# A change to a kernel

A Trainium2 kernel in Tile. Each change is traced through the code before it is run; then its result is given, and at the end why.

## The inputs

From the reference program:

~~~python
D_MODEL = 2048
BATCH = 1
SEQ = 1024
DEPTH = 1
A_HEADS = 8
A_HEAD_DIM = 128
A_WIDTH = A_HEADS * A_HEAD_DIM
CONV_WIDTH = 4
CHUNK_A = 64
B_GROUPS = 8
B_GROUP_DIM = 128
B_WIDTH = B_GROUPS * B_GROUP_DIM
CHUNK_B = 128
MIX_WIDTH = A_WIDTH + B_WIDTH
IN_SIZES = (3 * A_WIDTH, A_WIDTH, A_HEADS, A_HEADS, B_WIDTH, B_WIDTH, B_WIDTH)
IN_WIDTH = int(sum(IN_SIZES))
IN_SPLITS = tuple(int(s) for s in np.cumsum(IN_SIZES)[:-1])
EPS = 1e-6
kernel_name = "hymba_style_gdn_gmlp_hybrid"
_first_inputs = setup_inputs
_narrow_inputs = setup_inputs
~~~

The reference program's inputs, by name, type and shape:

~~~text
x: float32 [1, 1024, 2048]
norm_w: float32 [1, 2048]
w_in: float32 [1, 2048, 7184]
conv_w: float32 [1, 4, 3072]
a_log: float32 [1, 8]
dt_bias: float32 [1, 8]
head_norm_w: float32 [1, 128]
sgu_ln_w: float32 [1, 1024]
sgu_ln_b: float32 [1, 1024]
w_spatial: float32 [1, 8, 128, 128]
b_spatial: float32 [1, 8, 128]
w_out: float32 [1, 2048, 2048]
final_norm_w: float32 [2048]
~~~

## The kernel

This version passes the check below. Parts that the changes do not touch are left out, as marked.

~~~python
from contextlib import ExitStack
import concourse.bass as bass
import concourse.tile as tile
from concourse import mybir
from concourse.masks import make_identity
from concourse._compat import with_exitstack
F32 = mybir.dt.float32
F32R = mybir.dt.float32r
I32 = mybir.dt.int32
AF = mybir.ActivationFunctionType
ALU = mybir.AluOpType
AX = mybir.AxisListType
PSUM = bass.MemoryType.PSUM
DRAM = bass.MemoryType.DRAM
P = 128
DM = 2048
SEQ = 1024
T = 512
NHALF = SEQ // T
KT = DM // P
NT = T // P
H = 8
NG = 8
EPS = 1e-6
WARM = 8
@with_exitstack
def kernel_body(ctx, tc, x_tok, x_t, w_in, w_v0, w_vb, w_out, conv_w, norm_w, a_log, dt_bias,
                       hn_w, sgu_w, sgu_b, wsp_t, b_sp, fn_w, out):
    nc = tc.nc
    pool = lambda name, **kw: ctx.enter_context(tc.tile_pool(name=name, **kw))
    cst = pool("cst", bufs=1)
# ... lines 32 to 34 left out
    wk = pool("wk", bufs=2)
    sm = pool("sm", bufs=2)
    dr = pool("dr", bufs=2, space=DRAM)
    ps = pool("ps", bufs=1, space=PSUM)
    def proj_bank(name):
        return ps.tile([P, T], F32, tag="proj", bufs=3, name=name)
    def gen_bank(name):
        return ps.tile([P, T], F32, tag="gen", bufs=2, name=name)
    def bc(ap, shape):
        return ap.broadcast_to(shape)
    first = cst.tile([P, 1], F32, name="first")
    nc.vector.memset(first, 0.0)
    nc.scalar.copy(first, first)
    nw = cst.tile([P, KT], F32, name="nw")
    nc.scalar.dma_start(nw, norm_w)
    ident = cst.tile([P, P], F32, name="ident")
    make_identity(nc, ident)
    ones = cst.tile([P, P], F32, name="ones")
    nc.gpsimd.memset(ones, 1.0)
    bones = cst.tile([P, P], F32, name="bones")
    nc.gpsimd.memset(bones, 0.0)
    for c in range(2):
        nc.gpsimd.memset(bones[c * 64:(c + 1) * 64, c * 64:(c + 1) * 64], 1.0)
    tri = cst.tile([P, P], F32, name="tri")
    nc.gpsimd.affine_select(out=tri, in_=bones, compare_op=ALU.is_ge, fill=0.0, base=0,
                            pattern=[[1, P]], channel_multiplier=-1)
    up = cst.tile([P, 64], F32, name="up")
    nc.vector.tensor_copy(up[0:64, :], tri[0:64, 0:64])
    nc.vector.tensor_copy(up[64:128, :], tri[64:128, 64:128])
    cw = cst.tile([P, 24, 4], F32, name="cw")
    hnw = cst.tile([P, 1], F32, name="hnw")
    lnw = cst.tile([P, NG], F32, name="lnw")
    lnb = cst.tile([P, NG], F32, name="lnb")
    dtb = cst.tile([P, H], F32, name="dtb")
    ealog = cst.tile([P, H], F32, name="ealog")
    wmt = cst.tile([P, NG, P], F32, name="wmt")
    brow = cst.tile([P, NG, P], F32, name="brow")
    def conv_constants():
        nc.sync.dma_start(cw, conv_w)
        nc.sync.dma_start(dtb, dt_bias.partition_broadcast(P))
        nc.sync.dma_start(ealog, a_log.partition_broadcast(P))
    def late_constants():
        nc.sync.dma_start(hnw, hn_w)
        nc.sync.dma_start(lnw, sgu_w)
        nc.sync.dma_start(lnb, sgu_b)
        nc.sync.dma_start(wmt, wsp_t)
        nc.gpsimd.affine_select(out=wmt, in_=wmt, compare_op=ALU.is_ge, fill=0.0, base=0,
                                pattern=[[0, NG], [1, P]], channel_multiplier=-1)
        nc.sync.dma_start(brow, b_sp.partition_broadcast(P))
    warm = gen_bank("warm")
    for _ in range(WARM):
        nc.tensor.matmul(warm[:, 0:P], ones, ones, start=True, stop=True)
    state = cst.tile([P, H, P], F32, name="state")
    nc.gpsimd.memset(state, 0.0)
    tails = cst.tile([P, 24, 3], F32, name="tails")
    rstd = cst.tile([P, NHALF * NT], F32, name="rstd")
    tt = cst.tile([P, 2 * NT, P], F32, name="tt")
    nc.gpsimd.memset(tt, 0.0)
    mix_d = [dr.tile([2 * H, P, T], F32, name=f"mix_d{i}", bufs=1) for i in range(NHALF)]
    def rsqrt_(out_, a, shape, name):
        t_ = sm.tile(shape, F32, tag="rs_t", name=f"rst_{name}")
        m = sm.tile(shape, F32, tag="rs_m", name=f"rsm_{name}")
        nc.vector.tensor_scalar(out_.bitcast(I32), a.bitcast(I32), -0.5, 1597463007.0, op0=ALU.mult, op1=ALU.add)
        nc.vector.tensor_scalar(m, a, -0.5, None, op0=ALU.mult)
        for _ in range(3):
            nc.vector.tensor_tensor(t_, out_, out_, op=ALU.mult)
            nc.vector.tensor_tensor(t_, t_, m, op=ALU.mult)
            nc.vector.scalar_tensor_tensor(out_, t_, 1.5, out_, op0=ALU.add, op1=ALU.mult)
    def split(hi, lo, src):
        nc.scalar.copy(hi, src)
        nc.vector.tensor_tensor(lo, src, hi.bitcast(F32), op=ALU.subtract)
    xsq = {}
    def x_load(hf, k):
        tags = (("cv", 3), ("ut", 2), ("gae", 3), ("kd", 3), ("pc", 4)) + ((), (("bv", 2), ("kc", 2)))[hf == 0]
        tag, bufs = tags[k % len(tags)]
        xr = wk.tile([P, T], F32, tag=tag, bufs=bufs, name=f"xr{hf}_{k}")
        nc.sync.dma_start(xr, x_t[hf, :, k, :])
        xh = act.tile([P, T], F32R, tag="ah", name=f"xh{hf}_{k}")
        xl = act.tile([P, T], F32R, tag="al", name=f"xl{hf}_{k}")
        nc.scalar.activation(xh, xr, AF.Copy, scale=nw[:, k:k + 1])
        nc.vector.scalar_tensor_tensor(xl, xr, nw[:, k:k + 1], xh.bitcast(F32), op0=ALU.mult, op1=ALU.subtract)
        def squares():
            i = k % 2
            if k < 2:
                xsq[hf, i] = wk.tile([P, T], F32, tag="wq", bufs=2, name=f"xsq{hf}_{i}")
                nc.scalar.activation(xsq[hf, i], xr, AF.Square)
            else:
                nc.scalar.activation(xr, xr, AF.Square)
                (nc.vector, nc.gpsimd)[i].tensor_tensor(xsq[hf, i], xsq[hf, i], xr, op=ALU.add)
        return (xh, xl), squares
    def x_rstd(hf):
        nc.vector.tensor_tensor(xsq[hf, 0], xsq[hf, 0], xsq[hf, 1], op=ALU.add)
        yield W_RSTD
        sp = gen_bank(f"xs{hf}")
        for t in range(NT):
            nc.tensor.matmul(sp[:, t:t + 1], xsq[hf, 0][:, t * P:(t + 1) * P], ones[:, 0:1], start=True, stop=True)
        ms = sm.tile([P, NT], F32, tag="ms", name=f"ms{hf}")
        nc.vector.tensor_scalar(ms, sp[:, 0:NT], 1.0 / DM, EPS, op0=ALU.mult, op1=ALU.add)
        rsqrt_(rstd[:, hf * NT:(hf + 1) * NT], ms, [P, NT], f"x{hf}")
    def x_rows(hf):
        dg = wk.tile([P, NT, P], F32, tag="egr", bufs=1, name=f"dg{hf}")
        nc.vector.tensor_tensor(dg, bc(ident.unsqueeze(1), [P, NT, P]),
                                bc(rstd[:, hf * NT:(hf + 1) * NT].unsqueeze(2), [P, NT, P]), op=ALU.mult)
        rp = gen_bank(f"rp{hf}")
        nc.tensor.matmul(rp, ones, dg.rearrange("p t i -> p (t i)"), start=True, stop=True)
        rb = wk.tile([P, T], F32, tag="rb", bufs=1, name=f"rb{hf}")
        nc.scalar.copy(rb, rp)
        return rb
    def w_chunk(src, shape, name, keep=None):
        raw = wp.tile(shape, F32, tag="wr", bufs=3, name=f"wr{name}")
        nc.sync.dma_start(raw, src)
        hi, lo = keep or (wp.tile(shape, F32R, tag="wh", name=f"wh{name}"), wp.tile(shape, F32R, tag="wl", name=f"wl{name}"))
        split(hi, lo, raw)
        return hi, lo
    tasks = []
    def spawn(gen):
        n = next(gen, None)
        if n is not None:
            tasks.append([n, gen])
    def tick():
        for t_ in list(tasks):
            t_[0] -= 1
            if t_[0] <= 0:
                n = next(t_[1], None)
                if n is None:
                    tasks.remove(t_)
                else:
                    t_[0] = n
# ... lines 163 to 176 left out
    KH = 4
    V0 = 256 + 2 * H
    def w_tile(hf, ct, q):
        return w_chunk(w_in[ct, :, q * KH:(q + 1) * KH, :], [P, KH, P], f"{hf}_{ct}_{q}")
    def mm_k(acc, w, xs, k):
        hi, lo = w
        xh, xl = xs[k]
        kk, last = k % KH, k == KT - 1
        nc.tensor.matmul(acc, hi[:, kk, :], xh, start=(k == 0), stop=False)
        nc.tensor.matmul(acc, hi[:, kk, :], xl, start=False, stop=(last and lo is None))
        if lo is not None:
            nc.tensor.matmul(acc, lo[:, kk, :], xh, start=False, stop=last)
    def mm_chunk(acc, w, xs, q):
        for k in range(q * KH, (q + 1) * KH):
            mm_k(acc, w, xs, k)
            if k % 2 == 1 and k < KT - 1:
                tick()
    def project(hf, ct, xs, done):
        st = {}
        for q in range(KT // KH):
            def mm(w, q=q):
                if q == 0:
                    st["acc"] = proj_bank(f"acc{hf}_{ct}")
                mm_chunk(st["acc"], w, xs, q)
                if q == KT // KH - 1:
                    done(st["acc"])
                    tick()
            yield (lambda q=q: w_tile(hf, ct, q)), mm
    def first_tiles(hf, xs, env, done):
        accs, sqs = [], []
        for q in range(KT // 2):
            def prep(q=q):
                ks = slice(2 * q, 2 * q + 2)
                raw = wp.tile([P, 2, 2, P], F32, tag="wr", bufs=3, name=f"wrf{hf}_{q}")
                hi = wp.tile([P, 2, 2, P], F32R, tag="wh", name=f"whf{hf}_{q}")
                lo = wp.tile([P, 2, 2, P], F32R, tag="wl", name=f"wlf{hf}_{q}")
                sqs_, sqs[:] = list(sqs), []
                for i in range(2):
                    x, sq = x_load(hf, 2 * q + i)
                    xs.append(x)
                    sqs.append(sq)
                    nc.sync.dma_start(raw[:, i], w_in[(H, 0)[i], :, ks, :])
                    split(hi[:, i], lo[:, i], raw[:, i])
                vb = w_chunk(w_v0[q], [P, 2, V0], f"v0{hf}_{q}")
                for sq in sqs_ + (sqs if q == KT // 2 - 1 else []):
                    sq()
                if hf == 0 and q == 5:
                    conv_constants()
                return hi, lo, vb
            def mm(ws, q=q):
                hi, lo, (vh, vl) = ws
                if q == 0:
                    accs.extend(proj_bank(f"first{hf}_{i}") for i in range(3))
                    accs.extend(ps.tile([P, T], F32, tag="p1", bufs=2, name=f"first{hf}_{i}") for i in (3, 4))
                    accs.append(ps.tile([P, T], F32, tag="ds", bufs=1, name=f"first{hf}_5"))
# ... lines 232 to 251 left out
    def vsl(vn, t, c0, c1):
        return vn[c0 // T][:, t, c0 % T:c0 % T + c1 - c0]
    def task_gates(hf, accs, env, gt):
        ab = sm.tile([P, 2 * H, NT], F32, tag="ab", bufs=1, name=f"abv{hf}")
        for t in range(NT):
            nc.scalar.activation(ab[:, :, t], accs[t][:, 256:V0], AF.Copy, scale=rstd[:, hf * NT + t:hf * NT + t + 1])
        env["vn"] = [big.tile([P, NT, T], F32, tag="b8", name=f"vn{hf}_0")]
        env["st"] = sm.tile([P, NT, 4, 6], F32, tag="bst", bufs=1, name=f"bst{hf}")
        S8 = [P, H, NT]
        g8 = lambda nm: sm.tile(S8, F32, tag=f"g_{nm}", bufs=1, name=f"g{hf}_{nm}")
        fl = lambda ap: ap.rearrange("p h t -> p (h t)")
        beta, y, e, u, sp, d = g8("beta"), g8("y"), g8("e"), g8("u"), g8("sp"), g8("d")
# ... lines 264 to 266 left out
        nc.vector.tensor_scalar(beta, beta, 1.0, None, op0=ALU.add)
# ... lines 268 to 282 left out
        nc.vector.tensor_tensor(g, sp, bc(ealog.unsqueeze(2), S8), op=ALU.mult)
        nc.vector.tensor_scalar(g, g, -1.0, None, op0=ALU.mult)
        for t in range(NT):
            v = vsl(env["vn"], t, 0, 256)
            nc.scalar.copy(v, accs[t][:, 0:256])
            nc.vector.bn_stats(env["st"][:, t, 0, :], v)
        yield W_GATES
        gp = gen_bank(f"gp{hf}")
        gh = sm.tile([P, 2, 32], F32, tag="gh", bufs=1, name=f"gh{hf}")
        nc.vector.tensor_tensor(gh, bc(fl(g).unsqueeze(1), [P, 2, 32]), bc(bones[:, ::64].unsqueeze(2), [P, 2, 32]),
                                op=ALU.mult)
        nc.tensor.matmul(gp[:, 0:32], tri, fl(g), start=True, stop=True)
        nc.tensor.matmul(gp[:, 32:64], bones, fl(g), start=True, stop=True)
        nc.tensor.matmul(gp[:, 64:128], ones, gh.rearrange("p c k -> p (c k)"), start=True, stop=True)
        gc = sm.tile([P, 32], F32, tag="gs", bufs=1, name=f"gs{hf}")
        nc.scalar.copy(gc, gp[:, 0:32])
        eg, ekd = g8("eg"), g8("ekd")
        gam = sm.tile([P, 2, H, NT], F32, tag="gam", bufs=1, name=f"gam{hf}")
        nc.scalar.activation(fl(eg), gc, AF.Exp)
        nc.vector.tensor_tensor(fl(ekd), gp[:, 32:64], gc, op=ALU.subtract)
        nc.scalar.activation(ekd, ekd, AF.Exp)
        nc.scalar.activation(gam.rearrange("p c h t -> p c (h t)"), gp[:, 64:128].rearrange("p (c k) -> p c k", c=2), AF.Exp)
        yield 2
        gt.update(beta=beta, eg=eg, ekd=ekd, gam=gam)
        rp = gen_bank(f"gr{hf}")
        nc.tensor.transpose(out=rp[0:32, 0:P], in_=gc, identity=ident)
        nc.tensor.transpose(out=rp[0:32, P:2 * P], in_=fl(eg), identity=ident)
        rs = wk.tile([32, 2, P], F32, tag="tn", bufs=1, name=f"grs{hf}")
        nc.scalar.copy(rs, rp[0:32, 0:2 * P].rearrange("p (a c) -> p a c", a=2))
        gcd = dr.tile([2, H * NT, 64], F32, tag="gcd", name=f"gcd{hf}")
        egd = dr.tile([H, NT * P], F32, tag="egd", name=f"egd{hf}")
        nc.gpsimd.dma_start(gcd.rearrange("c a i -> a c i"), rs[:, 0, :].rearrange("p (c i) -> p c i", c=2))
        nc.gpsimd.dma_start(egd.rearrange("h (t i) -> (h t) i", i=P), rs[:, 1, :])
        em = big.tile([P, H * NT, 64], F32, tag="b8", name=f"em{hf}")
        for c in range(2):
            nc.gpsimd.dma_start(em[c * 64:(c + 1) * 64], gcd[c].partition_broadcast(64))
        yield 3
        for q in range(4):
            e4 = em[:, q * 8:(q + 1) * 8, :]
            nc.gpsimd.tensor_tensor(e4, e4, bc(gc[:, q * 8:(q + 1) * 8].unsqueeze(2), [P, 8, 64]), op=ALU.subtract)
            nc.vector.tensor_scalar(e4, e4, 0.0, None, op0=ALU.min)
            nc.scalar.activation(e4, e4, AF.Exp)
            nc.gpsimd.tensor_tensor(e4, e4, bc(up.unsqueeze(1), [P, 8, 64]), op=ALU.mult)
        gt.update(em=em, egd=egd)
    def scaled(acc, rb, name):
        a = wk.tile([P, T], F32, tag="pc", bufs=4, name=f"pc{name}")
        nc.vector.tensor_tensor(a, acc, rb, op=ALU.mult)
        return a
    def conv(hf, ct, acc, rb):
        acc = scaled(acc, rb, f"{hf}_{ct}")
        cv = wk.tile([P, T], F32, tag="cv", bufs=3, name=f"cv{hf}_{ct}")
        nc.scalar.activation(cv, acc, AF.Copy, scale=cw[:, ct, 3:4])
        for s in range(1, 4):
            w = cw[:, ct, 3 - s:4 - s]
            nc.vector.scalar_tensor_tensor(cv[:, s:], acc[:, :T - s], w, cv[:, s:], op0=ALU.mult, op1=ALU.add)
            if hf:
                nc.vector.scalar_tensor_tensor(cv[:, 0:s], tails[:, ct, 3 - s:3], w, cv[:, 0:s],
# ... lines 340 to 343 left out
    def swap(dst, src, y, name, eng, natural=False):
        yv = y if natural else y.rearrange("p (r t c) -> p t r c", t=NT, c=32)
        nc.vector.transpose(yv, src if natural else src.rearrange("p (t r c) -> p t r c", t=NT, c=32))
        d = dr.tile([4, 32, 4, P], F32, tag="swap", bufs=4, name=f"swap{name}")
        for b in range(4):
            yb = y[b * 32:(b + 1) * 32]
            if natural:
                eng.dma_start(d.rearrange("r p t (b c) -> b p t r c", c=32)[b], yb.rearrange("p (t r c) -> p t r c", t=NT, c=32))
            else:
                eng.dma_start(d[:, :, b, :].rearrange("r p f -> p r f"), yb.rearrange("p (r f) -> p r f", f=P))
        eng.dma_start(dst, d.rearrange("r p b f -> (r p) (b f)"))
        return dst if natural else dst.rearrange("p (b t c) -> p t b c", t=NT, c=32)
    def squares(z, name, bufs):
        s4 = sm.tile([P, NT], F32, tag=f"ss{bufs}", bufs=bufs, name=f"ss{name}")
        sq = wk.tile([P, 4, 32], F32, tag="sq", bufs=1, name=f"sq{name}")
        for t in range(NT):
            nc.scalar.activation(sq, z[:, t], AF.Square, accum_out=s4[:, t:t + 1])
        return s4
    W_SWO = 16
    W_SO0 = 4
    W_CONV = 7
    W_SWAP = 7
    W_SW0 = 4
    W_RSTD = 1
    RS = 4
    W_FIRST = 6
    W_DMA1 = 2
    W_DMA2 = 18
    W_GATES = 12
    W_LN = 12
    def task_k(hf, h, st, pr, acc):
        gt, hh = st["gt"], h % 2
        hd = pr["hd"][hh]
        cv, y = conv(hf, H + h, acc, st["rb"])
        k = pr["kq"][:, hh, 0, :]
        nc.scalar.activation(k, cv, AF.Silu)
        yield W_SW0
        z = swap(y, k, y, f"k{hf}_{h}", nc.sync)
        yield W_SWAP
        a = squares(z, f"k{hf}_{h}", 2)
        while "ekd" not in gt:
            yield 1
        rk = sm.tile([P, NT], F32, tag="rk", bufs=4, name=f"rk{hf}_{h}")
        cb = pr["c"][:, hh, :]
        ce = sm.tile([P, NT], F32, tag="ce", name=f"ce{hf}_{h}")
        nc.vector.tensor_scalar(a, a, EPS, None, op0=ALU.add)
        rsqrt_(ce, a, [P, NT], f"k{hf}_{h}")
        nc.vector.tensor_tensor(rk, ce, gt["beta"][:, h, :], op=ALU.mult)
        nc.vector.tensor_tensor(cb, rk, ce, op=ALU.mult)
        nc.vector.tensor_tensor(ce, cb, gt["eg"][:, h, :], op=ALU.mult)
        kc = wk.tile([P, NT, P], F32, tag="kc", name=f"kc{hf}_{h}")
        kd = wk.tile([P, NT, P], F32, tag="kd", bufs=3, name=f"kd{hf}_{h}")
        S4 = [P, NT, 4, 32]
        nc.gpsimd.tensor_tensor(kc.rearrange("p t (b c) -> p t b c", c=32), z, bc(ce.unsqueeze(2).unsqueeze(3), S4), op=ALU.mult)
        nc.vector.tensor_tensor(kd.rearrange("p t (b c) -> p t b c", c=32), z,
                                bc(gt["ekd"][:, h, :].unsqueeze(2).unsqueeze(3), S4), op=ALU.mult)
        hd.update(rk=rk, kc=kc, kd=kd)
    def task_q(hf, h, st, pr, acc):
        gt, hh = st["gt"], h % 2
        hd = pr["hd"][hh]
        cv, y = conv(hf, h, acc, st["rb"])
        kq = pr["kq"][:, hh]
        nc.scalar.activation(kq[:, 1, :], cv, AF.Silu)
        yield W_SW0
        z = swap(y, kq[:, 1, :], y, f"q{hf}_{h}", nc.sync)
        yield W_CONV + (W_FIRST if h == 0 else 0)
        while "em" not in gt or "kd" not in hd:
            yield 1
        egr = wk.tile([P, T], F32, tag="egr", bufs=1, name=f"egr{hf}_{h}")
        nc.gpsimd.dma_start(egr, gt["egd"][h, :].partition_broadcast(P))
        wq = wk.tile([P, NT, 4, 64], F32, tag="wq", bufs=2, name=f"wq{hf}_{h}")
        nc.gpsimd.tensor_tensor(wq[:, :, 1:3, :], kq[:, 1, :].rearrange("p (t c i) -> p t c i", c=2, i=64),
                                egr.rearrange("p (t c i) -> p t c i", c=2, i=64), op=ALU.mult)
        yield 1
        ga = gen_bank(f"ga{hf}_{h}").rearrange("p (t i) -> p t i", i=P)
        for t in range(NT):
            for c in range(2):
                cs = slice((2 * t + c) * 64, (2 * t + c + 1) * 64)
                nc.tensor.matmul(ga[c * 64:(c + 1) * 64, t, :], kq[:, 0, cs], kq[:, :, cs], start=True, stop=True)
        gl = wk.tile([P, NT, 64], F32, tag="gl", bufs=3, name=f"gl{hf}_{h}")
        em = gt["em"][:, h * NT:(h + 1) * NT, :]
        nc.vector.tensor_tensor(gl, ga[:, :, 0:64], em, op=ALU.mult)
        nc.sync.dma_start(pr["ld"][hh].rearrange("t p i -> p t i"), gl)
        gae = wk.tile([P, NT, P], F32, tag="gae", bufs=3, name=f"gae{hf}_{h}")
        for c in range(2):
            r = slice(c * 64, (c + 1) * 64)
            nc.gpsimd.memset(gae[r, :, (1 - c) * 64:(2 - c) * 64], 0.0)
            nc.vector.tensor_tensor(gae[r, :, r], ga[r, :, 64:128], em[r], op=ALU.mult)
        hd.update(gl=gl, gae=gae, wq=wq)
        hd["ssq"] = squares(z, f"q{hf}_{h}", 4)
        if hh == 1:
            spawn(task_pair(hf, h // 2, st, pr))
    def task_v(hf, h, st, pr, acc):
        hd = pr["hd"][h % 2]
        cv, y = conv(hf, 2 * H + h, acc, st["rb"])
        nc.scalar.activation(cv, cv, AF.Silu)
        yield W_SW0
        z = swap(y, cv, y, f"v{hf}_{h}", nc.sync)
        yield W_SWAP
        while "rk" not in hd:
            yield 1
        bv = wk.tile([P, NT, P], F32, tag="bv", name=f"bv{hf}_{h}")
        nc.gpsimd.tensor_tensor(bv.rearrange("p t (b c) -> p t b c", c=32), z, bc(hd["rk"].unsqueeze(2).unsqueeze(3), [P, NT, 4, 32]),
                                op=ALU.mult)
        hd["bv"] = bv
    def task_z(hf, h, st, pr, acc):
        acc = scaled(acc, st["rb"], f"z{hf}_{h}")
        z = wk.tile([P, T], F32, tag="z", bufs=2, name=f"z{hf}_{h}")
        nc.scalar.activation(z, acc, AF.Silu)
        pr["hd"][h % 2]["z"] = z
        return
        yield
    def task_pair(hf, p, st, pr):
        gt, heads = st["gt"], pr["hd"]
        nc.sync.dma_start(pr["cd"].rearrange("h t p -> p h t"), pr["c"])
        ld, cd, xd = pr["ld"], pr["cd"], pr["xd"]
        fs = big.tile([32, 2, 32, 32], F32, tag="b8", name=f"fs{hf}_{p}")
        lu, xu = fs[:, 0], fs[:, 1]
        cu = wk.tile([32, 32], F32, tag="cu", bufs=1, name=f"cu{hf}_{p}")
        ldv = ld.rearrange("h t (c s j) (z i) -> s z (h t c) j i", c=2, s=2, z=2)
        cdv = cd.rearrange("h t (c s j) -> s (h t c) j", c=2, s=2)
        for s in range(2):
            nc.gpsimd.dma_start(lu[s * 16:(s + 1) * 16], ldv[s, s])
            nc.gpsimd.dma_start(cu[s * 16:(s + 1) * 16], cdv[s])
        nc.gpsimd.memset(xu, 0.0)
        nc.gpsimd.memset(xu.rearrange("u i j -> u (i j)")[:, ::33], 1.0)
        tmp = wk.tile([32, 256], F32, tag="fst", bufs=1, name=f"fst{hf}_{p}")
        yield W_DMA1
        nc.vector.tensor_tensor(lu, lu, bc(cu.unsqueeze(1), [32, 32, 32]), op=ALU.mult)
        for k in range(31):
            n, m = 31 - k, k + 1
            tv = tmp[:, 0:n * m].rearrange("u (i j) -> u i j", j=m)
            nc.vector.tensor_tensor(tv, bc(lu[:, k, k + 1:].unsqueeze(2), [32, n, m]),
                                    bc(xu[:, k:k + 1, 0:m], [32, n, m]), op=ALU.mult)
            nc.vector.tensor_tensor(xu[:, k + 1:, 0:m], xu[:, k + 1:, 0:m], tv, op=ALU.subtract)
            yield 1
        xdv = xd.rearrange("h t (c s j) i -> s (h t c) (j i)", c=2, s=2)
        for s in range(2):
            nc.sync.dma_start(xdv[s], xu[s * 16:(s + 1) * 16].rearrange("u i j -> u (i j)"))
        tn = wk.tile([P, 2 * NT, 32], F32, tag="tn", bufs=1, name=f"tn{hf}_{p}")
        nc.sync.dma_start(tn, xd.rearrange("h t p i -> p (h t) i"))
        yield W_DMA2
        for q in range(0, P, 32):
            nc.vector.transpose(tt[q:q + 32, :, q:q + 32], tn[q:q + 32])
        nc.vector.tensor_scalar(pr["c"], pr["c"], -1.0, None, op0=ALU.mult)
        cv = pr["c"].rearrange("p h t -> p (h t)")
        yp = gen_bank(f"yp{hf}_{p}")[:, 0:256].rearrange("p (a i) -> p a i", i=32)
        ys = wk.tile([P, 2 * NT, 32], F32, tag="ys", bufs=1, name=f"ys{hf}_{p}")
        for c in range(2):
            a, b = c * 64, c * 64 + 32
            for u in range(2 * NT):
                nc.tensor.matmul(yp[b:b + 32, u, :], heads[u // NT]["gl"][a:a + 32, u % NT, 32:64], tn[a:a + 32, u, :],
                                 start=True, stop=True, tile_position=(a, b))
        for c in range(2):
            b = c * 64 + 32
            nc.vector.tensor_tensor(ys[b:b + 32], yp[b:b + 32], bc(cv[b:b + 32].unsqueeze(2), [32, 2 * NT, 32]),
                                    op=ALU.mult)
        yield 1
        for c in range(2):
            a, b = c * 64, c * 64 + 32
            for u in range(2 * NT):
                nc.tensor.matmul(yp[a:a + 32, u, :], ys[b:b + 32, u, :], tt[b:b + 32, u, b:b + 32],
                                 start=True, stop=True, tile_position=(b, a))
        for c in range(2):
            a, b = c * 64, c * 64 + 32
            nc.vector.tensor_copy(tt[a:a + 32, :, b:b + 32], yp[a:a + 32])
        yield 1
        while not all("bv" in hd for hd in heads):
            yield 1
        for h2, hd in enumerate(heads):
# ... lines 514 to 517 left out
                nc.tensor.matmul(upp[:, t, :], tt[:, u0 + t, :], hd["bv"][:, t, :], start=True, stop=True)
            ut = wk.tile([P, NT, P], F32, tag="ut", bufs=2, name=f"ut{nm}")
            nc.scalar.copy(ut, upp)
            wpp = gen_bank(f"wp{nm}").rearrange("p (t d) -> p t d", d=P)
            for t in range(NT):
                nc.tensor.matmul(wpp[:, t, :], hd["kc"][:, t, :], tt[:, u0 + t, :], start=True, stop=True)
            nc.vector.tensor_copy(hd["wq"][:, :, 0::3, :], wpp.rearrange("p t (c i) -> p t c i", i=64))
            hd["ut"] = ut
            hd["o"] = wk.tile([P, NT, P], F32, tag="o", bufs=2, name=f"o{nm}")
            yield 1
        def read(h2, n):
            t, c, hd = n // 2, n % 2, heads[h2]
            ra = slice(c * 64, (c + 1) * 64)
            pp = ps.tile([P, P], F32, tag="p1", bufs=2, name=f"p1_{hf}_{p}_{h2}_{n}")
            nc.tensor.matmul(pp, hd["wq"].rearrange("p t a i -> p t (a i)")[:, t, c * P:(c + 1) * P], state[:, 2 * p + h2, :],
                   start=True, stop=True)
            nc.vector.tensor_tensor(hd["ut"][ra, t, :], hd["ut"][ra, t, :], pp[ra, :], op=ALU.subtract)
            nc.scalar.copy(hd["o"][ra, t, :], pp[(1 - c) * 64:(2 - c) * 64, :])
        def write(h2, n):
            t, c, hd = n // 2, n % 2, heads[h2]
            ra = slice(c * 64, (c + 1) * 64)
            S, v = state[:, 2 * p + h2, :], hd["ut"][ra, t, :]
            ds = ps.tile([P, P], F32, tag="ds", bufs=1, name=f"ds_{hf}_{p}_{h2}_{n}")
            nc.tensor.matmul(ds, hd["kd"][ra, t, :], v, start=True, stop=True)
            nc.vector.scalar_tensor_tensor(S, S, gt["gam"][:, c, 2 * p + h2, t:t + 1], ds, op0=ALU.mult, op1=ALU.add)
        read(0, 0)
        yield 1
# ... lines 545 to 552 left out
        for h2, hd in enumerate(heads):
# ... lines 554 to 556 left out
                nc.tensor.matmul(at[:, t, :], hd["gae"][:, t, :], hd["ut"][:, t, :], start=True, stop=True)
            nc.vector.tensor_tensor(o, o, at, op=ALU.add)
            so = sm.tile([P, NT], F32, tag="so", name=f"so{nm}")
            ro = sm.tile([P, NT], F32, tag="ro", name=f"ro{nm}")
            for t in range(NT):
                sq = wk.tile([P, P], F32, tag="sq", bufs=1, name=f"so{nm}_{t}")
# ... lines 563 to 569 left out
            y = hd["ut"].rearrange("p t d -> p (t d)")
            hd["ot"] = swap(y, o.rearrange("p t d -> p (t d)"), y, f"o{nm}", nc.gpsimd, True)
            yield 1
        yield W_SWO
        while not all("z" in hd for hd in heads):
            yield 1
        for h2, hd in enumerate(heads):
            nm = f"{hf}_{p}_{h2}"
            mx = hd["o"].rearrange("p t d -> p (t d)")
            nc.vector.scalar_tensor_tensor(mx, hd["ot"], hnw[:, 0:1], hd["z"], op0=ALU.mult, op1=ALU.mult)
            nc.sync.dma_start(mix_d[hf][2 * p + h2], mx)
    def new_pair(hf, p):
        return dict(kq=big.tile([P, 2, 2, T], F32, tag="b8", name=f"kq{hf}_{p}"),
                    c=sm.tile([P, 2, NT], F32, tag="cc", name=f"cc{hf}_{p}"),
                    ld=dr.tile([2, NT, P, 64], F32, tag="ld", name=f"ld{hf}_{p}"),
                    cd=dr.tile([2, NT, P], F32, tag="cd", name=f"cd{hf}_{p}"),
                    xd=dr.tile([2, NT, P, 32], F32, tag="xd", name=f"xd{hf}_{p}"),
                    hd=[{}, {}])
    def group_a(hf, xs, st):
        pr = [None]
        def first_done(accs):
            if hf == 0:
                late_constants()
            st["gt"] = {}
            st["rb"] = x_rows(hf)
            spawn(task_gates(hf, accs[2:6], st, st["gt"]))
            pr[0] = new_pair(hf, 0)
            spawn(task_k(hf, 0, st, pr[0], accs[0]))
            spawn(task_q(hf, 0, st, pr[0], accs[1]))
        yield from first_tiles(hf, xs, st, first_done)
        for p in range(H // 2):
            def new(p=p):
                pr[0] = new_pair(hf, p)
            jobs = [(H, task_k, 0), (0, task_q, 0), (H, task_k, 1), (0, task_q, 1), (2 * H, task_v, 0), (2 * H, task_v, 1),
                    (3 * H, task_z, 0), (3 * H, task_z, 1)]
            for ct, task, i in jobs[2 if p == 0 else 0:]:
                def done(acc, ct=ct, task=task, h=2 * p + i, first=(i == 0 and ct == H)):
                    if first:
                        new()
                    spawn(task(hf, h, st, pr[0], acc))
                yield from project(hf, ct + 2 * p + i, xs, done)
    def brow_prep():
        for q in range(2):
            rw = gen_bank(f"rw{q}")
            nc.tensor.matmul(rw, ones, wmt[:, q * 4:(q + 1) * 4, :].rearrange("p g t -> p (g t)"), start=True, stop=True)
            for g4 in range(4):
                g = q * 4 + g4
                nc.vector.scalar_tensor_tensor(brow[:, g, :], rw[:, g4 * P:(g4 + 1) * P], lnb[:, g:g + 1], brow[:, g, :],
                                               op0=ALU.mult, op1=ALU.add)
    def task_ln(hf, vn, stt, sb):
        mv = sm.tile([P, NT, 2], F32, tag="mv", name=f"mv{hf}")
        rv = sm.tile([P, NT], F32, tag="rv", name=f"rv{hf}")
        va = sm.tile([P, NT], F32, tag="va", name=f"va{hf}")
# ... lines 623 to 640 left out
    def spatial(hf, vn, sb, g):
        sp = gen_bank(f"sp{hf}_{g}").rearrange("p (t i) -> p t i", i=P)
        for t in range(NT):
            nc.tensor.matmul(sp[:, t, :], vsl(vn, t, g * P, (g + 1) * P), wmt[:, g, :], start=True, stop=True)
        s1 = wk.tile([P, NT, P], F32, tag="ut", bufs=2, name=f"s1{hf}_{g}")
        nc.vector.scalar_tensor_tensor(s1, sp, lnw[:, g:g + 1], bc(brow[:, g, :].unsqueeze(1), [P, NT, P]),
                                       op0=ALU.mult, op1=ALU.add)
        s1f = s1.rearrange("p t i -> p (t i)")
        nc.gpsimd.tensor_tensor(s1f, s1f, sb["rb"], op=ALU.mult)
        sb[g] = s1f
    def task_u(hf, g, sb, acc):
        while g not in sb:
            yield 1
        nc.vector.tensor_tensor(sb[g], sb[g], acc, op=ALU.mult)
    def task_zb(hf, g, vn, sb, acc):
        za = scaled(acc, sb["rb"], f"zb{hf}_{g}")
        z = wk.tile([P, T], F32, tag="z", bufs=2, name=f"zb{hf}_{g}")
        nc.scalar.activation(z, za, AF.Silu)
        mx = wk.tile([P, T], F32, tag="kc", bufs=2, name=f"mb{hf}_{g}")
        nc.vector.tensor_tensor(mx, sb[g], z, op=ALU.mult)
        nc.sync.dma_start(mix_d[hf][H + g], mx)
        yield 1
        if g + 2 < NG:
            spatial(hf, vn, sb, g + 2)
    def group_b(hf, xs, st):
        env, sb = {}, {}
        for blk in range(1, 4):
            for k2 in range(KT // 2):
                def mm(w, blk=blk, k2=k2):
                    hi, lo = w
                    if blk == 1 and k2 == 0:
                        sb["rb"] = st["rb"]
                        env["vn"] = st["vn"] + [big.tile([P, NT, T], F32, tag="b8", name=f"vn{hf}_1")]
# ... lines 674 to 697 left out
    def task_out(hf, cb, acc, env, ts):
        for t in ts:
            h, ss, st = env["h"][t], env["ss"][:, t, :], env["st"][:, t, :]
            xr = wk.tile([P, T], F32, tag="z", bufs=2, name=f"xres{hf}_{cb}_{t}")
# ... lines 702 to 704 left out
            sq = wk.tile([P, T], F32, tag="o", bufs=2, name=f"sqh{hf}_{cb}_{t}")
# ... lines 706 to 711 left out
            if cb == 3:
# ... lines 713 to 721 left out
                for q in (0, 2, 1, 3):
# ... lines 723 to 725 left out
                    elif q == 2:
                        nc.vector.tensor_scalar(h[:, cs], h[:, cs], y, None, op0=ALU.mult)
                    else:
                        nc.vector.scalar_tensor_tensor(h[:, cs], h[:, cs], y, env["fw"][q], op0=ALU.mult, op1=ALU.mult)
                    if len(ts) == 1:
                        nc.sync.dma_start(out[r0:r0 + P, cs], h[:, cs])
                    elif q % 2:
                        c2 = slice((q - 1) * T, (q + 1) * T)
                        nc.sync.dma_start(out[r0:r0 + P, c2], h[:, c2])
    def out_phase(hf):
        env = {"mx": [], "w": {}}
        end = hf == NHALF - 1
        spare = [("kd", 3), ("gae", 3), ("ut", 2), ("pc", 4), ("cv", 3), ("wq", 2), ("egr", 1), ("bv", 2), ("rb", 1),
                 ("kc", 2)]
        spare = [tb for tb in spare for _ in range(tb[1])]
        def keep(k):
            if k >= KT - 4 or k == 0:
                return None
            return [wk.tile([P, 1, T], F32R, tag=tag, bufs=bufs, name=f"wk{i}_{k}")
                    for i, (tag, bufs) in enumerate(spare[2 * k - 2:2 * k])]
        def prep(cb, k, late):
            if late:
                return env["w"][k]
            w = w_chunk(w_out[cb, k], [P, 1, T], f"o{hf}_{cb}_{k}", keep(k) if end and cb == 3 else None)
            env["w"][k] = w
            if cb == 0:
                mr = wk.tile([P, T], F32, tag="cv", bufs=3, name=f"mr{hf}_{k}")
                nc.scalar.dma_start(mr, mix_d[hf][k])
                mh = act.tile([P, T], F32R, tag="ah", name=f"mh{hf}_{k}")
                ml = act.tile([P, T], F32R, tag="al", name=f"ml{hf}_{k}")
                split(mh, ml, mr)
                env["mx"].append((mh, ml))
            return w
        def mm(w, cb, k, late, k1):
            hi, lo = w
            if cb == 0 and k == 0:
                env["h"] = [big.tile([P, DM], F32, tag="b8", name=f"h{hf}_{t}") for t in range(NT)]
                env["ss"] = sm.tile([P, NT, 4], F32, tag="ssh", bufs=1, name=f"ssh{hf}")
                env["st"] = sm.tile([P, NT, 5], F32, tag="sth", bufs=1, name=f"sth{hf}")
                env["fw"] = []
                for c in range(4):
                    f = wk.tile([P, T], F32, tag=("bv", "bv", "kc", "kc")[c], bufs=2, name=f"fw{hf}_{c}")
                    nc.gpsimd.dma_start(f, fn_w[c * T:(c + 1) * T].partition_broadcast(P))
                    env["fw"].append(f)
            if k == 0:
                if cb % 2 == 0:
                    acc = [proj_bank(f"oa{hf}_{cb}_{t}") for t in range(3)]
                else:
                    acc = [ps.tile([P, T], F32, tag="p1", bufs=2, name=f"oa{hf}_{cb}_{t}") for t in range(2)]
                    acc += [ps.tile([P, T], F32, tag="ds", bufs=1, name=f"oa{hf}_{cb}_2")]
                env["acc"] = acc + [gen_bank(f"oa{hf}_{cb}_3")]
            acc = env["acc"]
            mh, ml = env["mx"][k]
            ts = (NT - 1,) if late else range(NT - 1) if end and cb == 3 and k else range(NT)
            for t in ts:
                tsl = slice(t * P, (t + 1) * P)
                nc.tensor.matmul(acc[t], mh[:, tsl], hi[:, 0, :], start=(k == 0), stop=False)
                nc.tensor.matmul(acc[t], mh[:, tsl], lo[:, 0, :], start=False, stop=False)
# ... lines 784 to 786 left out
            if k == k1:
                spawn(task_out(hf, cb, acc, env, ts))
            tick()
        def chunk(cb, k, late=False, k1=KT - 1):
            return (lambda: prep(cb, k, late)), (lambda w: mm(w, cb, k, late, k1))
        for cb in range(4):
            for k in range(KT):
                yield chunk(cb, k)
        if end:
            for k in reversed(range(1, KT)):
                yield chunk(3, k, True, 1)
    def program():
        for hf in range(NHALF):
            xs, st = [], {}
            yield from group_a(hf, xs, st)
            if hf == 0:
                brow_prep()
            yield from group_b(hf, xs, st)
            yield from out_phase(hf)
# ... lines 806 to 832 left out
def kernel(**inputs):
    import concourse.bacc as bacc
    from concourse.bass_utils import run_bass_kernel_spmd
    arrays = layout(**inputs)
    nc = bacc.Bacc("TRN2", target_bir_lowering=False, num_devices=1)
    args = [nc.dram_tensor(n, a.shape, mybir.dt.from_np(a.dtype), kind="ExternalInput").ap() for n, a in arrays.items()]
    out = nc.dram_tensor("out", (SEQ, DM), F32, kind="ExternalOutput").ap()
    with tile.TileContext(nc) as tc:
        kernel_body(tc, *args, out)
    r = run_bass_kernel_spmd(nc, [arrays], core_ids=[0])
    return r.results[0]["out"].reshape(1, SEQ, DM)
~~~

## The check

Each version is built for the chip and then run in the instruction-level simulator with its race detector on. The run must end, and the outputs must be finite and agree with the reference within bounds. A version can fail by a data race, a semaphore race, a deadlock, NaN or inf, wrong values, a read of memory that it has not written, or a refusal by the build. The simulator fills memory that was never written with NaN and refuses most reads of bytes that still belong to an earlier tile. Tile gives a tile its slot at its first write; tiles of one tag take their slots in the order in which the code first writes them, while other ready work may be reordered; a deadlock over slots is found when the kernel is built.

## Change 1, to the kernel above

~~~diff
--- before.py
+++ after.py
@@ -58,9 +58,10 @@
     tri = cst.tile([P, P], F32, name="tri")
     nc.gpsimd.affine_select(out=tri, in_=bones, compare_op=ALU.is_ge, fill=0.0, base=0,
                             pattern=[[1, P]], channel_multiplier=-1)
-    up = cst.tile([P, 64], F32, name="up")
-    nc.vector.tensor_copy(up[0:64, :], tri[0:64, 0:64])
-    nc.vector.tensor_copy(up[64:128, :], tri[64:128, 64:128])
+    cap = cst.tile([P, 64], F32, name="cap")
+    for c in range(2):
+        r = slice(c * 64, (c + 1) * 64)
+        nc.vector.tensor_scalar(cap[r, :], tri[r, r], -1.0, 1e30, op0=ALU.add, op1=ALU.mult)
     cw = cst.tile([P, 24, 4], F32, name="cw")
     hnw = cst.tile([P, 1], F32, name="hnw")
     lnw = cst.tile([P, NG], F32, name="lnw")
@@ -86,6 +87,10 @@
         nc.tensor.matmul(warm[:, 0:P], ones, ones, start=True, stop=True)
     state = cst.tile([P, H, P], F32, name="state")
     nc.gpsimd.memset(state, 0.0)
+    vz = [[cst.tile([P, P], F32, name=f"vz{i}_{c}") for c in range(2)] for i in range(2)]
+    for i in range(2):
+        for c in range(2):
+            nc.gpsimd.memset(vz[i][c], 0.0)
     tails = cst.tile([P, 24, 3], F32, name="tails")
     rstd = cst.tile([P, NHALF * NT], F32, name="rstd")
     tt = cst.tile([P, 2 * NT, P], F32, name="tt")
@@ -132,7 +137,7 @@
         nc.vector.tensor_scalar(ms, sp[:, 0:NT], 1.0 / DM, EPS, op0=ALU.mult, op1=ALU.add)
         rsqrt_(rstd[:, hf * NT:(hf + 1) * NT], ms, [P, NT], f"x{hf}")
     def x_rows(hf):
-        dg = wk.tile([P, NT, P], F32, tag="egr", bufs=1, name=f"dg{hf}")
+        dg = wk.tile([P, NT, P], F32, tag="o", bufs=2, name=f"dg{hf}")
         nc.vector.tensor_tensor(dg, bc(ident.unsqueeze(1), [P, NT, P]),
                                 bc(rstd[:, hf * NT:(hf + 1) * NT].unsqueeze(2), [P, NT, P]), op=ALU.mult)
         rp = gen_bank(f"rp{hf}")
@@ -296,23 +301,22 @@
         nc.tensor.matmul(gp[:, 64:128], ones, gh.rearrange("p c k -> p (c k)"), start=True, stop=True)
         gc = sm.tile([P, 32], F32, tag="gs", bufs=1, name=f"gs{hf}")
         nc.scalar.copy(gc, gp[:, 0:32])
-        eg, ekd = g8("eg"), g8("ekd")
+        eg, egs, ekd = g8("eg"), g8("egs"), g8("ekd")
         gam = sm.tile([P, 2, H, NT], F32, tag="gam", bufs=1, name=f"gam{hf}")
         nc.scalar.activation(fl(eg), gc, AF.Exp)
+        for c in range(2):
+            nc.scalar.activation(fl(egs)[(1 - c) * 64:(2 - c) * 64], gc[c * 64:(c + 1) * 64], AF.Exp)
         nc.vector.tensor_tensor(fl(ekd), gp[:, 32:64], gc, op=ALU.subtract)
         nc.scalar.activation(ekd, ekd, AF.Exp)
         nc.scalar.activation(gam.rearrange("p c h t -> p c (h t)"), gp[:, 64:128].rearrange("p (c k) -> p c k", c=2), AF.Exp)
         yield 2
-        gt.update(beta=beta, eg=eg, ekd=ekd, gam=gam)
+        gt.update(beta=beta, eg=eg, egs=egs, ekd=ekd, gam=gam)
         rp = gen_bank(f"gr{hf}")
         nc.tensor.transpose(out=rp[0:32, 0:P], in_=gc, identity=ident)
-        nc.tensor.transpose(out=rp[0:32, P:2 * P], in_=fl(eg), identity=ident)
-        rs = wk.tile([32, 2, P], F32, tag="tn", bufs=1, name=f"grs{hf}")
-        nc.scalar.copy(rs, rp[0:32, 0:2 * P].rearrange("p (a c) -> p a c", a=2))
+        rs = wk.tile([32, P], F32, tag="tn", bufs=1, name=f"grs{hf}")
+        nc.scalar.copy(rs, rp[0:32, 0:P])
         gcd = dr.tile([2, H * NT, 64], F32, tag="gcd", name=f"gcd{hf}")
-        egd = dr.tile([H, NT * P], F32, tag="egd", name=f"egd{hf}")
-        nc.gpsimd.dma_start(gcd.rearrange("c a i -> a c i"), rs[:, 0, :].rearrange("p (c i) -> p c i", c=2))
-        nc.gpsimd.dma_start(egd.rearrange("h (t i) -> (h t) i", i=P), rs[:, 1, :])
+        nc.gpsimd.dma_start(gcd.rearrange("c a i -> a c i"), rs.rearrange("p (c i) -> p c i", c=2))
         em = big.tile([P, H * NT, 64], F32, tag="b8", name=f"em{hf}")
         for c in range(2):
             nc.gpsimd.dma_start(em[c * 64:(c + 1) * 64], gcd[c].partition_broadcast(64))
@@ -320,10 +324,9 @@
         for q in range(4):
             e4 = em[:, q * 8:(q + 1) * 8, :]
             nc.gpsimd.tensor_tensor(e4, e4, bc(gc[:, q * 8:(q + 1) * 8].unsqueeze(2), [P, 8, 64]), op=ALU.subtract)
-            nc.vector.tensor_scalar(e4, e4, 0.0, None, op0=ALU.min)
+            nc.vector.tensor_tensor(e4, e4, bc(cap.unsqueeze(1), [P, 8, 64]), op=ALU.min)
             nc.scalar.activation(e4, e4, AF.Exp)
-            nc.gpsimd.tensor_tensor(e4, e4, bc(up.unsqueeze(1), [P, 8, 64]), op=ALU.mult)
-        gt.update(em=em, egd=egd)
+        gt.update(em=em)
     def scaled(acc, rb, name):
         a = wk.tile([P, T], F32, tag="pc", bufs=4, name=f"pc{name}")
         nc.vector.tensor_tensor(a, acc, rb, op=ALU.mult)
@@ -367,7 +370,7 @@
     W_RSTD = 1
     RS = 4
     W_FIRST = 6
-    W_DMA1 = 2
+    W_DMA1 = 6
     W_DMA2 = 18
     W_GATES = 12
     W_LN = 12
@@ -383,21 +386,22 @@
         a = squares(z, f"k{hf}_{h}", 2)
         while "ekd" not in gt:
             yield 1
-        rk = sm.tile([P, NT], F32, tag="rk", bufs=4, name=f"rk{hf}_{h}")
-        cb = pr["c"][:, hh, :]
+        nk = sm.tile([P, NT], F32, tag="rk", bufs=4, name=f"nk{hf}_{h}")
+        cb = sm.tile([P, NT], F32, tag="cc", bufs=4, name=f"cc{hf}_{h}")
         ce = sm.tile([P, NT], F32, tag="ce", name=f"ce{hf}_{h}")
         nc.vector.tensor_scalar(a, a, EPS, None, op0=ALU.add)
         rsqrt_(ce, a, [P, NT], f"k{hf}_{h}")
-        nc.vector.tensor_tensor(rk, ce, gt["beta"][:, h, :], op=ALU.mult)
-        nc.vector.tensor_tensor(cb, rk, ce, op=ALU.mult)
-        nc.vector.tensor_tensor(ce, cb, gt["eg"][:, h, :], op=ALU.mult)
+        nc.vector.tensor_tensor(nk, ce, a, op=ALU.mult)
+        nc.vector.tensor_tensor(cb, ce, ce, op=ALU.mult)
+        nc.vector.tensor_tensor(cb, cb, gt["beta"][:, h, :], op=ALU.mult)
+        nc.vector.tensor_tensor(ce, cb, gt["ekd"][:, h, :], op=ALU.mult)
         kc = wk.tile([P, NT, P], F32, tag="kc", name=f"kc{hf}_{h}")
         kd = wk.tile([P, NT, P], F32, tag="kd", bufs=3, name=f"kd{hf}_{h}")
         S4 = [P, NT, 4, 32]
-        nc.gpsimd.tensor_tensor(kc.rearrange("p t (b c) -> p t b c", c=32), z, bc(ce.unsqueeze(2).unsqueeze(3), S4), op=ALU.mult)
-        nc.vector.tensor_tensor(kd.rearrange("p t (b c) -> p t b c", c=32), z,
-                                bc(gt["ekd"][:, h, :].unsqueeze(2).unsqueeze(3), S4), op=ALU.mult)
-        hd.update(rk=rk, kc=kc, kd=kd)
+        nc.gpsimd.tensor_tensor(kc.rearrange("p t (b c) -> p t b c", c=32), z,
+                                bc(gt["eg"][:, h, :].unsqueeze(2).unsqueeze(3), S4), op=ALU.mult)
+        nc.vector.tensor_tensor(kd.rearrange("p t (b c) -> p t b c", c=32), z, bc(ce.unsqueeze(2).unsqueeze(3), S4), op=ALU.mult)
+        hd.update(nk=nk, c=cb, kc=kc, kd=kd)
     def task_q(hf, h, st, pr, acc):
         gt, hh = st["gt"], h % 2
         hd = pr["hd"][hh]
@@ -409,11 +413,10 @@
         yield W_CONV + (W_FIRST if h == 0 else 0)
         while "em" not in gt or "kd" not in hd:
             yield 1
-        egr = wk.tile([P, T], F32, tag="egr", bufs=1, name=f"egr{hf}_{h}")
-        nc.gpsimd.dma_start(egr, gt["egd"][h, :].partition_broadcast(P))
+        em = gt["em"][:, h * NT:(h + 1) * NT, :]
+        nc.gpsimd.tensor_tensor(em, em, bc(hd["c"].unsqueeze(2), [P, NT, 64]), op=ALU.mult)
         wq = wk.tile([P, NT, 4, 64], F32, tag="wq", bufs=2, name=f"wq{hf}_{h}")
-        nc.gpsimd.tensor_tensor(wq[:, :, 1:3, :], kq[:, 1, :].rearrange("p (t c i) -> p t c i", c=2, i=64),
-                                egr.rearrange("p (t c i) -> p t c i", c=2, i=64), op=ALU.mult)
+        nc.gpsimd.tensor_copy(wq[:, :, 1:3, :], kq[:, 1, :].rearrange("p (t c i) -> p t c i", c=2, i=64))
         yield 1
         ga = gen_bank(f"ga{hf}_{h}").rearrange("p (t i) -> p t i", i=P)
         for t in range(NT):
@@ -421,7 +424,6 @@
                 cs = slice((2 * t + c) * 64, (2 * t + c + 1) * 64)
                 nc.tensor.matmul(ga[c * 64:(c + 1) * 64, t, :], kq[:, 0, cs], kq[:, :, cs], start=True, stop=True)
         gl = wk.tile([P, NT, 64], F32, tag="gl", bufs=3, name=f"gl{hf}_{h}")
-        em = gt["em"][:, h * NT:(h + 1) * NT, :]
         nc.vector.tensor_tensor(gl, ga[:, :, 0:64], em, op=ALU.mult)
         nc.sync.dma_start(pr["ld"][hh].rearrange("t p i -> p t i"), gl)
         gae = wk.tile([P, NT, P], F32, tag="gae", bufs=3, name=f"gae{hf}_{h}")
@@ -440,10 +442,10 @@
         yield W_SW0
         z = swap(y, cv, y, f"v{hf}_{h}", nc.sync)
         yield W_SWAP
-        while "rk" not in hd:
+        while "nk" not in hd:
             yield 1
         bv = wk.tile([P, NT, P], F32, tag="bv", name=f"bv{hf}_{h}")
-        nc.gpsimd.tensor_tensor(bv.rearrange("p t (b c) -> p t b c", c=32), z, bc(hd["rk"].unsqueeze(2).unsqueeze(3), [P, NT, 4, 32]),
+        nc.gpsimd.tensor_tensor(bv.rearrange("p t (b c) -> p t b c", c=32), z, bc(hd["nk"].unsqueeze(2).unsqueeze(3), [P, NT, 4, 32]),
                                 op=ALU.mult)
         hd["bv"] = bv
     def task_z(hf, h, st, pr, acc):
@@ -455,21 +457,16 @@
         yield
     def task_pair(hf, p, st, pr):
         gt, heads = st["gt"], pr["hd"]
-        nc.sync.dma_start(pr["cd"].rearrange("h t p -> p h t"), pr["c"])
-        ld, cd, xd = pr["ld"], pr["cd"], pr["xd"]
+        ld, xd = pr["ld"], pr["xd"]
         fs = big.tile([32, 2, 32, 32], F32, tag="b8", name=f"fs{hf}_{p}")
         lu, xu = fs[:, 0], fs[:, 1]
-        cu = wk.tile([32, 32], F32, tag="cu", bufs=1, name=f"cu{hf}_{p}")
         ldv = ld.rearrange("h t (c s j) (z i) -> s z (h t c) j i", c=2, s=2, z=2)
-        cdv = cd.rearrange("h t (c s j) -> s (h t c) j", c=2, s=2)
         for s in range(2):
             nc.gpsimd.dma_start(lu[s * 16:(s + 1) * 16], ldv[s, s])
-            nc.gpsimd.dma_start(cu[s * 16:(s + 1) * 16], cdv[s])
         nc.gpsimd.memset(xu, 0.0)
         nc.gpsimd.memset(xu.rearrange("u i j -> u (i j)")[:, ::33], 1.0)
         tmp = wk.tile([32, 256], F32, tag="fst", bufs=1, name=f"fst{hf}_{p}")
         yield W_DMA1
-        nc.vector.tensor_tensor(lu, lu, bc(cu.unsqueeze(1), [32, 32, 32]), op=ALU.mult)
         for k in range(31):
             n, m = 31 - k, k + 1
             tv = tmp[:, 0:n * m].rearrange("u (i j) -> u i j", j=m)
@@ -485,8 +482,6 @@
         yield W_DMA2
         for q in range(0, P, 32):
             nc.vector.transpose(tt[q:q + 32, :, q:q + 32], tn[q:q + 32])
-        nc.vector.tensor_scalar(pr["c"], pr["c"], -1.0, None, op0=ALU.mult)
-        cv = pr["c"].rearrange("p h t -> p (h t)")
         yp = gen_bank(f"yp{hf}_{p}")[:, 0:256].rearrange("p (a i) -> p a i", i=32)
         ys = wk.tile([P, 2 * NT, 32], F32, tag="ys", bufs=1, name=f"ys{hf}_{p}")
         for c in range(2):
@@ -496,8 +491,7 @@
                                  start=True, stop=True, tile_position=(a, b))
         for c in range(2):
             b = c * 64 + 32
-            nc.vector.tensor_tensor(ys[b:b + 32], yp[b:b + 32], bc(cv[b:b + 32].unsqueeze(2), [32, 2 * NT, 32]),
-                                    op=ALU.mult)
+            nc.scalar.activation(ys[b:b + 32], yp[b:b + 32], AF.Copy, scale=-1.0)
         yield 1
         for c in range(2):
             a, b = c * 64, c * 64 + 32
@@ -531,14 +525,15 @@
             pp = ps.tile([P, P], F32, tag="p1", bufs=2, name=f"p1_{hf}_{p}_{h2}_{n}")
             nc.tensor.matmul(pp, hd["wq"].rearrange("p t a i -> p t (a i)")[:, t, c * P:(c + 1) * P], state[:, 2 * p + h2, :],
                    start=True, stop=True)
-            nc.vector.tensor_tensor(hd["ut"][ra, t, :], hd["ut"][ra, t, :], pp[ra, :], op=ALU.subtract)
-            nc.scalar.copy(hd["o"][ra, t, :], pp[(1 - c) * 64:(2 - c) * 64, :])
+            rq, h = slice((1 - c) * 64, (2 - c) * 64), 2 * p + h2
+            nc.vector.tensor_tensor(vz[h2][c][ra, :], hd["ut"][ra, t, :], pp[ra, :], op=ALU.subtract)
+            nc.scalar.activation(hd["o"][ra, t, :], pp[rq, :], AF.Copy, scale=gt["egs"][rq, h, t:t + 1])
+            nc.scalar.copy(hd["ut"][ra, t, :], vz[h2][c][ra, :])
         def write(h2, n):
             t, c, hd = n // 2, n % 2, heads[h2]
-            ra = slice(c * 64, (c + 1) * 64)
-            S, v = state[:, 2 * p + h2, :], hd["ut"][ra, t, :]
+            S = state[:, 2 * p + h2, :]
             ds = ps.tile([P, P], F32, tag="ds", bufs=1, name=f"ds_{hf}_{p}_{h2}_{n}")
-            nc.tensor.matmul(ds, hd["kd"][ra, t, :], v, start=True, stop=True)
+            nc.tensor.matmul(ds, hd["kd"][:, t, :], vz[h2][c], start=True, stop=True)
             nc.vector.scalar_tensor_tensor(S, S, gt["gam"][:, c, 2 * p + h2, t:t + 1], ds, op0=ALU.mult, op1=ALU.add)
         read(0, 0)
         yield 1
@@ -580,9 +575,7 @@
             nc.sync.dma_start(mix_d[hf][2 * p + h2], mx)
     def new_pair(hf, p):
         return dict(kq=big.tile([P, 2, 2, T], F32, tag="b8", name=f"kq{hf}_{p}"),
-                    c=sm.tile([P, 2, NT], F32, tag="cc", name=f"cc{hf}_{p}"),
                     ld=dr.tile([2, NT, P, 64], F32, tag="ld", name=f"ld{hf}_{p}"),
-                    cd=dr.tile([2, NT, P], F32, tag="cd", name=f"cd{hf}_{p}"),
                     xd=dr.tile([2, NT, P, 32], F32, tag="xd", name=f"xd{hf}_{p}"),
                     hd=[{}, {}])
     def group_a(hf, xs, st):
@@ -735,7 +728,7 @@
     def out_phase(hf):
         env = {"mx": [], "w": {}}
         end = hf == NHALF - 1
-        spare = [("kd", 3), ("gae", 3), ("ut", 2), ("pc", 4), ("cv", 3), ("wq", 2), ("egr", 1), ("bv", 2), ("rb", 1),
+        spare = [("kd", 3), ("gae", 3), ("ut", 2), ("pc", 4), ("cv", 3), ("wq", 2), ("bv", 2), ("rb", 1),
                  ("kc", 2)]
         spare = [tb for tb in spare for _ in range(tb[1])]
         def keep(k):
~~~

### Trace

1. Hunks in order.
   - `up` (0/1 mask) becomes `cap` [128, 64], written by VectorE from `tri`.
   - Four `vz` tiles [128, 128] are added in `cst`, memset to 0.
   - `dg` moves from tag `egr` to tag `o` (bufs 2).
   - Gates: `egs` is added, `egd` and the second transpose go, `rs` shrinks to [32, P], and `em` is capped by `cap`.
   - `W_DMA1` goes from 2 to 6.
   - `task_k`: `rk` becomes `nk`, `cb` becomes its own tile (tag `cc`, bufs 4), and the scales of `kc` and `kd` change.
   - `task_q`: `egr` goes, `em` is scaled by `hd["c"]`, and `wq` is a plain copy.
   - `task_v` uses `nk`.
   - `task_pair`: `cd`, `cu` and the `lu` scaling go, and `ys` becomes a ScalarE copy with scale -1.
   - `read`/`write` use `vz` and full 128-row `kd`.
   - `new_pair` loses `c` and `cd`.
   - `out_phase`: `("egr", 1)` leaves `spare`.

2. `cap`: `tri[r, r]` holds 1 or 0, so `(x - 1) * 1e30` gives 0 or -1e30. `min` then `Exp` gives exp of a value at most 0, or exp of -1e30, which is 0. ScalarE gives 0 for very negative input. Before the cap, `em` is a difference of gate sums and is finite. Does any inf arise? No: the `min` runs before `Exp`, as it did for the constant 0.

3. `egs`: for c=0, partitions 64:128 are written from `gc[0:64]`; for c=1, 0:64 from `gc[64:128]`. All 128 rows are written. In `read`, c=0 gives `rq` = 64:128, and `egs[64:128]` holds exp of the gates of rows 0:64, matching the destination `o[0:64]`. Name and row agree.

4. `wq`: slots 1:3 hold q, and 0::3 still come from `wpp`. For c=0, columns 0:128 are slots 0 and 1, so output rows 0:64 are w and 64:128 are q. For c=1, slots 2 and 3 give q in rows 0:64 and w in 64:128. The unscaled q read is multiplied by `egs` in the ScalarE copy, which replaces `egr`. Closed.

5. `vz`: is the zero half ever dirty? `read` writes only `vz[h2][c][ra, :]`, so for c=0 rows 64:128 stay 0 from the memset. `write` contracts 128 rows of `kd`, of which the other half meets zeros; `kd` is written on all partitions in `task_k`. The next `read` with the same h2 and c comes a tile later, and Tile orders its write after the `ds` matmul and the copy to `ut`. Closed.

6. Scaling algebra: previously `lu[u, j, i]` was multiplied by `cu` along i, and `ys` by -c. Now row j of `em` carries c_j = beta/|k|^2, so `gl` and `gae` both carry it, `bv` = |k| times v and `kd` carries c. With u' = u/c the system matrix is the diagonal similarity of the old one: old rk/c = 1/ce = ce·a, which is `nk`. `kc` drops c and keeps `eg`. These agree. `hd["c"]` is set in the same `update` as `kd`, which `task_q` waits for. `em` is scaled once per head, on that head's four columns.

7. `nk` = ce·a after `rsqrt_`. That routine writes `out_`, `t_` and `m`, never `a`, so `a` is intact.

8. `dg` in `o`: at hf=0 this is the first `o` tile; at hf=1 the earlier holders are `sqh` tiles of a finished phase. The name `egr` then has no user left besides `spare`, which the last hunk handles. Space: `vz` adds 4 × 512 = 2048 bytes per partition, `egr` frees 2048; the rest is a few hundred bytes.

9. `spare`, counted. Before: kd 0-2, gae 3-5, ut 6-7, pc 8-11, cv 12-14, wq 15-16, egr 17, bv 18-19, rb 20, kc 21-22, so 23 entries. After: wq 15-16, bv 17-18, rb 19, kc 20-21, so 22 entries. `keep(k)` returns None for k=0 and k≥12, so k=1..11 take `spare[2k-2:2k]`. k=1 takes kd, kd; k=6 takes pc, pc (10, 11); k=11 takes indices 20 and 21. The length is enough, so no unpacking error occurs.

10. Which tiles does k=11 take? Before: `rb` and one `kc`; entry 22, the second `kc`, was never taken. After: `kc` and `kc`, both slots of a tag with bufs 2. Who else holds `kc` then? `env["fw"]` uses `("bv", "bv", "kc", "kc")[c]`, so fw2 and fw3 hold both `kc` slots from cb=0.

11. When are they freed? In `task_out` with cb=3, the `else` branch reads `env["fw"][q]` for each t. The first branch and lines 706-711 are left out. q=2 is done by a `tensor_scalar` without `fw`, so the `else` serves some of 0, 1, 3. Could it be only 0 or 1? Those tiles are the two `bv` slots, and the former k=10 took both `bv` slots at the same cb=3, needing fw0 and fw1 gone before the late pass; the former version passes. So `else` serves q=3, and fw3 lives in `kc` until the last `task_out`.

12. Following it at hf=1: cb=3, k=11, `w_chunk` splits into `hi` and `lo`, both tag `kc`. One takes fw2's slot; the other must wait for fw3's last read. That read is in `task_out(..., ts=(3,))`, spawned when the late chunk k=1 ends. The late chunks run k=15 down to 1, and at k=11 use `env["w"][11]`, hence both kept tiles, for `acc[3]`. The normal pass at k=11 reads both too, for t=0..2. So the `lo` write waits for fw3's release, the release waits for `acc[3]`, and `acc[3]` waits for `lo`. No ordering of ready work breaks this cycle.

13. Weighing: the arithmetic, mask and `vz` rewrites trace clean. The shifted `spare` list gives k=11 a second `kc` slot still owned by fw3, a cycle certain on every schedule and met when slots are assigned at build. The residual doubt is the hidden first branch in `task_out`. The forecast is a slot deadlock.

Verdict before the run: it deadlocks (chance of passing: 7 in 100).

### Result

The version deadlocked.

~~~text
DeadlockException: Deadlock detected!
Tile xres1_3_2_17462 (needed by I-17463, InstDMACopy from kernel.py::695) is waiting for a slot of tag 'z' of pool 'wk' (bufs=2); all of that tag's slots are held by xres1_3_0_17419, xres1_3_1_17439.
Tile wk1_11_17318 (needed by I-17322, InstTensorTensor from kernel.py::110) is waiting for a slot of tag 'kc' of pool 'wk' (bufs=2); all of that tag's slots are held by fw1_3_16166, wk0_11_17317.
If the tiles on a line above must be live at the same time, raise bufs= for their tag or give some of them another tag.
  line 833, in kernel: with tile.TileContext(nc) as tc:
~~~

## Trying a fix

Steps 9 to 12 found it: `wk0_11` and `fw1_3` fill tag `kc` (bufs=2), so `wk1_11` waits; `xres1_3_2` waits behind on `z`. Dropping `("egr", 1)` did it. The repair needs one 2 KiB slot idle by then; `vz` offers it.

~~~diff
--- before.py
+++ after.py
@@ -88,8 +88,6 @@
     state = cst.tile([P, H, P], F32, name="state")
     nc.gpsimd.memset(state, 0.0)
-    vz = [[cst.tile([P, P], F32, name=f"vz{i}_{c}") for c in range(2)] for i in range(2)]
-    for i in range(2):
-        for c in range(2):
-            nc.gpsimd.memset(vz[i][c], 0.0)
+    vz = wk.tile([P, 2, 2, P], F32, tag="vz", bufs=1, name="vz")
+    nc.gpsimd.memset(vz, 0.0)
     tails = cst.tile([P, 24, 3], F32, name="tails")
     rstd = cst.tile([P, NHALF * NT], F32, name="rstd")
@@ -527,12 +525,12 @@
                    start=True, stop=True)
             rq, h = slice((1 - c) * 64, (2 - c) * 64), 2 * p + h2
-            nc.vector.tensor_tensor(vz[h2][c][ra, :], hd["ut"][ra, t, :], pp[ra, :], op=ALU.subtract)
+            nc.vector.tensor_tensor(vz[ra, h2, c, :], hd["ut"][ra, t, :], pp[ra, :], op=ALU.subtract)
             nc.scalar.activation(hd["o"][ra, t, :], pp[rq, :], AF.Copy, scale=gt["egs"][rq, h, t:t + 1])
-            nc.scalar.copy(hd["ut"][ra, t, :], vz[h2][c][ra, :])
+            nc.scalar.copy(hd["ut"][ra, t, :], vz[ra, h2, c, :])
         def write(h2, n):
             t, c, hd = n // 2, n % 2, heads[h2]
             S = state[:, 2 * p + h2, :]
             ds = ps.tile([P, P], F32, tag="ds", bufs=1, name=f"ds_{hf}_{p}_{h2}_{n}")
-            nc.tensor.matmul(ds, hd["kd"][:, t, :], vz[h2][c], start=True, stop=True)
+            nc.tensor.matmul(ds, hd["kd"][:, t, :], vz[:, h2, c, :], start=True, stop=True)
             nc.vector.scalar_tensor_tensor(S, S, gt["gam"][:, c, 2 * p + h2, t:t + 1], ds, op0=ALU.mult, op1=ALU.add)
         read(0, 0)
@@ -729,5 +727,5 @@
         env = {"mx": [], "w": {}}
         end = hf == NHALF - 1
-        spare = [("kd", 3), ("gae", 3), ("ut", 2), ("pc", 4), ("cv", 3), ("wq", 2), ("bv", 2), ("rb", 1),
+        spare = [("kd", 3), ("gae", 3), ("ut", 2), ("pc", 4), ("cv", 3), ("wq", 2), ("vz", 1), ("bv", 2), ("rb", 1),
                  ("kc", 2)]
         spare = [tb for tb in spare for _ in range(tb[1])]
~~~

The list has 23 entries again: k=9 takes `wq` and `vz`, k=11 takes `rb` and one `kc`, leaving `fw1_3` its slot. `vz` is last read by the same `write` as `kd`, whose slots k=1 already takes. One tile of 2048 bytes replaces four of 512, so space holds. Left are faults the build stop hid: wrong values, or pairs overlapping on the shared `vz` in the hidden loop. A pass is likely. Chance of passing: 84 in 100.

The patched version passed the check.

The run confirms that the cycle over `kc` is gone and that the rest of change 1, hidden until then by the build stop, stays within the check's bounds; it was not run on a chip. The patch cures the fault and gives up no part of the change: `vz` only moves to pool `wk`, as one tile. That pairs do not overlap on `vz` rested on left-out lines. No printed line shows a second place to mend.

## Why change 1 failed

The rule is that a kept tile may take only a slot whose earlier holder can be read for the last time without waiting for the kept tile. It comes from slot assignment at first write, as the check describes it, and from `bufs`, which the message gives. Before the change `("egr", 1)` held the index that kept k=11 on `rb` and a single `kc` slot, the one that fw2 had left.

On a chip. The build stops while the instructions are being ordered, so no program exists and nothing reaches a chip.

The trace in hindsight. Steps 9 to 12 decided it, and their counts and indices recount correctly. The cycle that step 12 closes through `acc[3]` also closes through `acc[0]` to `acc[2]`, which read `lo` of k=11 in the ordinary pass and whose `task_out` comes before the last read of fw3. Step 11 rested on left-out lines of `task_out`; the message, with fw3 as a holder, settles that doubt. Steps 2 to 7 were not run by the first build; the patched version ran that arithmetic, with `vz` as one tile, and passed.

To carry over. When an entry leaves, joins or moves within a list that is cut by index into pool tags, recount which tags every later index now takes, and ask of each tile that still holds a slot of that tag whether its last read waits for the new holder.
